# A change to a kernel

A Trainium2 kernel in raw Bass. Each change is traced through the code before it is run; then its result is given, and at the end why.

## The inputs

From the reference program:

~~~python
D_MODEL = 1024
BATCH = 1
SEQ = 256
DEPTH = 2
CHUNK = 64
D_MIX = D_MODEL
GM_WIDTH = D_MIX // 2
GM_HEADS = 8
GM_HEAD_DIM = GM_WIDTH // GM_HEADS
GM_BLOCK = 128
SB_WIDTH = D_MIX - GM_WIDTH
SB_HEADS = 8
SB_HEAD_DIM = SB_WIDTH // SB_HEADS
SB_BLOCK = 128
IN_COLS = 2 * GM_WIDTH + 3 * SB_WIDTH
PEER_HEADS = 8
PEER_QUERY_DIM = 256
PEER_HALF = PEER_QUERY_DIM // 2
N_KEYS = 128
N_EXPERTS = N_KEYS * N_KEYS
PEER_TOPK = 16
PEER_BLOCK = 128
ADA_SCALE = 0.5
EPS = 1e-6
N_EVEN = (DEPTH + 1) // 2
N_ODD = DEPTH // 2
D_FF = 2816
FFN_RES = 0.5
NORM_EPS = 1e-6
POOL_WINDOWS = (2, 4, 8, 16)
N_POOL_GROUPS = 4
POOL_WIDTH = D_MODEL // 2
POOL_GROUP = POOL_WIDTH // N_POOL_GROUPS
CONV_WIDTH = D_MODEL // 2
CONV_KERNEL = 31
AB_IN = POOL_WIDTH + 2 * CONV_WIDTH
AB_OUT = POOL_WIDTH + CONV_WIDTH
N_HEADS = 16
HEAD_DIM = 64
ATTN_WIDTH = N_HEADS * HEAD_DIM
N_IDX_HEADS = 8
IDX_DIM = 64
TOPK_MAX = 256
Q_BLOCK = 128
C_IN = sum(C_SPLITS)
REL_BUCKETS = 32
REL_MAX_DIST = 128
def setup_inputs(seed=0):
    out = dict(first_inputs(seed))
    for name, value in second_inputs(seed + 1).items():
        if name != "x":
            out[name + "_2"] = value
    for name, value in third_inputs(seed + 2).items():
        if name != "x":
            out[name + "_3"] = value
    return out
def setup_inputs(seed=0):
    import zlib
    import numpy as np
    out = dict(_drawn_inputs(seed))
    spreads = {}
    factors = {'d_skip_3': 2.758}
    for name, (base, spread) in spreads.items():
        noise = np.random.default_rng([zlib.crc32(name.encode()), seed]).standard_normal(out[name].shape)
        drawn = base * np.exp(spread * noise) if base else spread * noise
        out[name] = __import__('jax').numpy.asarray(drawn.astype(out[name].dtype))
    for name, factor in factors.items():
        out[name] = (out[name] * factor).astype(out[name].dtype)
    return out
~~~

## The kernel

This version passes the check below. Parts that the changes do not touch are left out, as marked.

~~~python
from collections import namedtuple
from contextlib import ExitStack, contextmanager
import math
import numpy as np
import concourse.bass as bass
from concourse import mybir
ALU = mybir.AluOpType
ACT = mybir.ActivationFunctionType
AX = mybir.AxisListType
F32 = mybir.dt.float32
F32R = mybir.dt.float32r
I32 = mybir.dt.int32
U32 = mybir.dt.uint32
P = 128
D = 1024
KT = D // P
SEQ = 256
NB = SEQ // P
HALF = D // 2
RING = 6
SLOT = 2048
BANK = 512
DFF = 2816
FF_COLS = 256
FF_STEPS = DFF // FF_COLS
EPS = 1e-6
# ... lines 27 to 31 left out
SIDE_RING = 6
SIDE_COLS = 1024
SIDE_GROUP = 2
# ... lines 35 to 47 left out
SSM_H = SSM_G * SSM_R
SSM_P = 64
def shape_constants():
    i = np.arange(P)
    eye = np.eye(P)
    before = i[:, None] < i[None, :]
    upto = i[:, None] <= i[None, :]
    strict3 = np.concatenate([before, np.ones((P, P)), before], 1)
    count = np.minimum(np.arange(SEQ)[None] + 1, np.array([2, 4, 8, 16])[:, None])
# ... lines 57 to 64 left out
    parts = {
# ... lines 66 to 75 left out
        "neghalf": np.full((P, 32), -0.5),
        "invcount": np.tile((1.0 / count[:, :16]).reshape(1, -1), (P, 1)),
# ... lines 78 to 80 left out
    for name, a in parts.items():
        where[name] = (at, at + a.shape[1])
        at += a.shape[1]
    return np.concatenate([np.asarray(a, np.float32) for a in parts.values()], 1), where
PARAM_GROUPS = [
    [("norm_mix", 16), ("norm_ffn", 16)],
    [("conv_w_3", 128)],
# ... lines 88 to 94 stand in the diff
    def __init__(self, nc, a):
        self.nc, self.a = nc, a
        self.ctx = ExitStack()
        self.n_stage = 0
    def sb(self, name, shape, dt=F32, ctx=None):
        if ctx is not None:
            name = f"{name}_{self.n_stage}"
        return (ctx or self.ctx).enter_context(self.nc.sbuf_tensor(name, shape, dt))
    def place(self):
        nc = self.nc
        consts, where = shape_constants()
        self.X = self.sb("X", [P, NB, D])
        self.hT = self.sb("hT", [P, KT, SEQ])
        self.ring = self.sb("ring", [P, RING, SLOT])
        self.cst = self.sb("cst", [P, consts.shape[1]])
# ... lines 110 to 112 left out
        self.ident = table("ident")
        self.anti = table("anti")
        self.upto = table("upto")
        self.after = table("after")
# ... lines 117 to 122 left out
        self.neghalf = table("neghalf")
        self.invcount = table("invcount")
        self.onehot = table("onehot")
        self.prm = self.sb("prm", [P, len(PARAM_GROUPS), P])
        self.ms = self.sb("ms", [P, NB])
        self.rstd = self.sb("rstd", [P, NB])
        self.mu = self.sb("mu", [P, NB])
        self.negmu = self.sb("negmu", [P, NB])
        self.xn = self.sb("xn", [P, NB, D])
        self.cact = self.sb("cact", [P, KT])
        self.first_mod = self.sb("first_mod", [P, 2 * KT])
        self.mod = self.sb("mod", [P, 48])
        self.modA = self.sb("modA", [P, 2, KT])
        self.gate = self.sb("gate", [P, 2, D])
        self.PS = self.ctx.enter_context(nc.psum_tensor("PS", [P, 8, BANK], F32))
        self.banks = [[nc.alloc_semaphore(f"stage{b}_{i}") for i in range(24)] for b in range(2)]
        self.w_landed = [nc.alloc_semaphore(f"w_landed{i}") for i in range(RING)]
        self.w_used = nc.alloc_semaphore("w_used")
        self.side_landed = [nc.alloc_semaphore(f"ada_landed{i}") for i in range(SIDE_RING)]
        self.side_used = nc.alloc_semaphore("ada_used")
        self.u_landed = [nc.alloc_semaphore(f"u_landed{i}") for i in range(URING)]
        self.v_landed = [nc.alloc_semaphore(f"v_landed{i}") for i in range(VRING)]
        self.u_used = nc.alloc_semaphore("u_used")
        self.v_used = nc.alloc_semaphore("v_used")
        self.gain_landed = nc.alloc_semaphore("gain_landed")
        self.gains = 0
    def col(self, name, j=0):
        for g, rows in enumerate(PARAM_GROUPS):
            at = 0
            for n, count in rows:
                if n == name:
                    return self.prm[:, g, at + j:at + count]
                at += count
        raise KeyError(name)
    def plan(self):
        a = self.a
        def lin(w, jobs):
            out = []
            for cols in jobs:
                cols = [cols] if isinstance(cols, tuple) else cols
                width = sum(n for _, n in cols)
                for g in range(w.shape[0] // 512):
                    rows = w[g * 512:(g + 1) * 512, :].rearrange("(k p) n -> p k n", p=P)
# ... lines 166 to 198 left out
        stages += [("ffn1_3", ffn(a["ffn1_w_gate_3"], a["ffn1_w_up_3"], a["ffn1_w_down_3"])),
                   ("ssm_in", lin(w3, [(6144, 32)] + [(2048 + c, 512) for c in range(0, 4096, 512)])),
                   ("ssm_z", lin(w3, full(2048) + [(6176 + c, 512) for c in range(0, 3072, 512)])),
                   ("ssm_out", lin(a["w_ssm_out_3"], full(D))),
                   ("att_out", lin(w3, [(9248 + c, 512) for c in range(0, 2048, 512)]) + lin(a["w_att_out_3"], full(D))),
                   ("mix3_out", lin(a["w_o_3"], full(D))),
# ... lines 205 to 209 left out
        self.landed_at, total = [], [0] * RING
        for n, chunk in enumerate(self.chunks):
            total[n % RING] += 16 * (len(chunk[1]) if chunk[0] == "lin" else 1)
            self.landed_at.append(total[n % RING])
        self.issued = self.taken = 0
    def load_weights(self, sp, name, side=None, hold=None, ahead=RING):
        end = self.chunk_end.get(name, self.taken)
        last = min(len(self.chunks), end + ahead)
        side_last = min(self.side_end, self.side_taken + side + SIDE_RING) if side is not None else self.side_issued
        side_first, first = self.side_issued, self.issued
        for n in range(first, last):
            due = side_last if name == "ahead" else side_first + -(-(side_last - side_first) * 3 * (n - first + 1) // (2 * (last - first)))
            self.load_side(sp, min(due, side_last))
            if hold and n == end:
                sp.wait_ge(*hold)
            if n >= RING:
                sp.wait_ge(self.w_used, n - RING + 1)
            slot = self.ring[:, n % RING, :]
            kind, what = self.chunks[n]
            if kind == "lin":
                for at, w, width, src in what:
                    dst = slot[:, 0:4 * width].rearrange("p (k n) -> p k n", k=4)[:, :, at:at + w]
                    sp.dma_start(dst, src).then_inc(self.w_landed[n % RING], 16)
            else:
                dst = slot.rearrange("p (k n) -> p k n", k=2)
                sp.dma_start(dst, what).then_inc(self.w_landed[n % RING], 16)
        self.load_side(sp, side_last)
        self.issued = max(first, last)
    def plan_side(self):
        order = [(0, 0), (0, 1), (0, 2), (1, 0), (1, 1), (1, 2)]
        self.side_chunks = [(l, g, k, h) for l, g in order for k in range(KT) for h in range(SIDE_GROUP)]
        self.side_issued = self.side_taken = self.side_end = 0
    def load_side(self, sp, upto):
        for n in range(self.side_issued, upto):
            if n >= SIDE_RING:
                sp.wait_ge(self.side_used, n - SIDE_RING + 1)
            l, g, k, h = self.side_chunks[n]
            c = (SIDE_GROUP * g + h) * SIDE_COLS
            sp.dma_start(self.side_ring[:, n % SIDE_RING, :],
                         self.a["ada_w"][l, k * P:(k + 1) * P, c:c + SIDE_COLS]).then_inc(self.side_landed[n % SIDE_RING], 16)
        self.side_issued = max(self.side_issued, upto)
    def sum_side(self, ve, count):
        for n in range(self.side_taken, self.side_taken + count):
            l, g, k, h = self.side_chunks[n]
            ve.wait_ge(self.side_landed[n % SIDE_RING], 16 * (n // SIDE_RING + 1))
            slot, acc, c = self.side_ring[:, n % SIDE_RING, :], self.side_acc[:, SIDE_GROUP * g + h, :], self.cact[:, k:k + 1]
            if k == 0:
                self.nc.vector.tensor_scalar(acc, slot, c, None, ALU.mult).then_inc(self.side_used, 1)
            else:
                self.nc.vector.scalar_tensor_tensor(acc, slot, c, acc, ALU.mult, ALU.add).then_inc(self.side_used, 1)
            if h == SIDE_GROUP - 1:
                self.nc.vector.drain()
        self.side_taken += count
    def sum_columns(self, out, v):
        for k in range(KT):
            ins = self.nc.tensor.matmul(out[:, k:k + 1], self.side_acc[:, v, k * P:(k + 1) * P], self.ones[:, 0:1],
                                        start=True, stop=True, skip_group_check=True)
        return ins
# ... lines 268 to 282 left out
    def stage(self, names, weights=None, side=None, hold=None, ahead=RING):
# ... lines 284 to 291 left out
            def _(pool):
                nc.gpsimd.sem_clear(range(other[0].num, other[-1].num + 1))
            if weights or side is not None:
                @block.sync
                def _(sp):
                    self.load_weights(sp, weights, side, hold, 2 if hold else ahead)
            yield block, namedtuple("StageSemaphores", names)(*mine[:len(names)])
    def norm_vector(self, ve, S, scale, shift, between=None):
        nc = self.nc
        for b in range(NB):
            nc.vector.tensor_tensor_reduce(self.xn[:, b, :], self.X[:, b, :], self.X[:, b, :], 1.0 / D, EPS,
                                           ALU.mult, ALU.add, self.ms[:, b:b + 1])
        nc.vector.drain().then_inc(S.n_ms, 1)
        if between:
            between()
        ve.wait_ge(S.n_rstd, 1)
        for b in range(NB):
            nc.vector.tensor_scalar(self.xn[:, b, :], self.X[:, b, :], self.rstd[:, b:b + 1], None,
                                    ALU.mult).then_inc(S.n_xn, 1)
        self.evacuate_tiles(ve, nc.vector, S, 1, scale, shift)
    def norm_gpsimd(self, pool, S):
        pool.wait_ge(S.n_ms, 1)
        self.nc.gpsimd.tensor_tensor(self.rstd[:], self.ms[:], self.neghalf[:, 0:NB], ALU.pow).then_inc(S.n_rstd, 1)
    def keep_clock(self, bank, count):
        for _ in range(count):
            self.nc.tensor.matmul(self.PS[:, bank, 0:P], self.ones, self.ident, start=True, stop=True, skip_group_check=True)
    def norm_tensor(self, pe, S, src=None, lead=17, pause=4, bank=2):
        nc = self.nc
        self.keep_clock(bank, lead)
        for b in range(NB):
            pe.wait_ge(S.n_xn, b + 1)
            for g in range(2):
                for j in range(4):
                    k = 4 * g + j
                    ins = nc.tensor.transpose(self.PS[:, 4 + 2 * b + g, j * P:(j + 1) * P],
# ... lines 327 to 336 stand in the diff
                    src = self.PS[:, 4 + 2 * b + g, j * P:(j + 1) * P]
                    bias = shift[:, k:k + 1] if shift is not None else 0.0
                    if odd:
                        if shift is None:
                            ins = ops.tensor_scalar(out, src, scale[:, k:k + 1], None, ALU.mult)
                        else:
                            ins = ops.tensor_scalar(out, src, scale[:, k:k + 1], bias, ALU.mult, ALU.add)
                    elif shift is None:
                        ins = ops.activation(out, src, ACT.Copy, scale=scale[:, k:k + 1])
                    else:
                        ins = ops.activation(out, src, ACT.Identity, bias=bias, scale=scale[:, k:k + 1])
                ins.then_inc(first if first is not None and b == 0 else S.n_hT, 1)
    def norm_scalar(self, act, S, scale, shift):
        self.evacuate_tiles(act, self.nc.scalar, S, 0, scale, shift)
    N_HT = 4
    def project(self, pe, S, jobs, actT, kts, first=0):
        nc = self.nc
        for j, (kind, w) in enumerate(jobs, first):
            pair = 2 * (j % 2)
            if j >= 2:
                pe.wait_ge((S.p_free0, S.p_free1)[j % 2], 2 * (j // 2))
# ... lines 358 to 374 left out
        self.half_slots, self.ahead, self.plain = slots, 0, ()
# ... lines 376 to 381 left out
    def weights_hi(self, act, S, first, last):
        for n in range(self.base + first, self.base + last):
# ... lines 384 to 388 left out
            self.nc.scalar.copy(self.w_hi_ring[:, i, :], self.ring[:, n % RING, :]).then_inc(S.w_hi, 1)
# ... lines 390 to 395 left out
    def tokens_hi(self, act, S, hh):
        act.drain()
        for g in range(2):
            if g == 1:
                act.wait_ge(S.n_hT, self.N_HT)
            self.nc.scalar.copy(hh[:, 4 * g:4 * g + 4, 0, :], self.hT[:, 4 * g:4 * g + 4, :]).then_inc(S.h_hi, 1)
# ... lines 402 to 407 left out
    def project_halves(self, pe, S, jobs, tok_hi, tok_lo, kts, first=0, ready=None):
        nc = self.nc
        for j, kind in enumerate(jobs, first):
            pair = 2 * (j % 2)
            if j >= 2:
                pe.wait_ge((S.p_free0, S.p_free1)[j % 2], 2 * (j // 2))
            for g in range(kts // 4):
# ... lines 415 to 422 left out
                for kk in range(4):
                    k = 4 * g + kk
                    st, sp = k == 0, k == kts - 1
                    if kind == "T":
                        for b in range(NB):
# ... lines 428 to 430 left out
                            ins = nc.tensor.matmul(out, tok_lo[:, k, tok], w_hi[:, kk, :], start=False, stop=sp, skip_group_check=True)
                    else:
                        for t in range(4):
                            out, col = self.PS[:, pair + t // 2, (t % 2) * SEQ:(t % 2 + 1) * SEQ], slice(t * P, (t + 1) * P)
                            nc.tensor.matmul(out, w_hi[:, kk, col], tok_hi[:, k, :], start=(st and t % 2 == 0), stop=False, skip_group_check=True)
                            nc.tensor.matmul(out, w_hi[:, kk, col], tok_lo[:, k, :], start=False, stop=False, skip_group_check=True)
                            ins = nc.tensor.matmul(out, w_lo[:, kk, col], tok_hi[:, k, :], start=False, stop=sp, skip_group_check=True)
                ins.then_inc(self.w_used, 1)
    def leave(self, eng, j, per=2):
        eng.wait_ge(self.w_used, self.base + (j + 1) * per)
    def bank(self, j, e):
# ... lines 442 to 504 stand in the diff
                "n_ms n_rstd n_tr hT_hi hT_split first_hi first_lo w_hi w_lo silu_done hid_ready hid_turned hid_hi hid_lo first_out l_mu l_ms l_var l_rstd", name) as (block, S):
            silu = self.sb("silu_gate", [P, NB, FF_COLS], ctx=ctx)
            hid = self.sb("hidden", [P, NB, FF_COLS], ctx=ctx)
            hidT_hi = self.sb("hiddenT_hi", [P, 2, SEQ], F32R, ctx=ctx)
            hidT_lo = self.sb("hiddenT_lo", [P, 2, SEQ], F32R, ctx=ctx)
            hT_hi = self.sb("hT_hi", [P, KT, SEQ], F32R, ctx=ctx)
            hT_lo = self.sb("hT_lo", [P, KT, SEQ], F32R, ctx=ctx)
# ... lines 512 to 514 left out
            if layer_norm:
                lnp = self.sb("ln_params", [P, 2, D], ctx=ctx)
                ln_landed = nc.alloc_semaphore("ln_landed_" + name)
            base = self.taken
            last = 3 * FF_STEPS - 1
# ... lines 520 to 522 left out
            def count(n, i, per):
# ... lines 524 to 531 left out
            def up(pe, c, i, parity, half, head=False):
                pe.wait_ge(*((S.first_lo, 1) if c == 0 else (S.w_lo, count(c + 1, i, 3 * WINDOWS))))
# ... lines 534 to 544 left out
            def turn(pe, s, i, parity):
                pe.wait_ge(S.hid_ready, count(s + 1, i, WINDOWS))
# ... lines 547 to 551 left out
            def down(pe, s, c, i, first=False):
                pe.wait_ge(S.w_lo, count(c + 1, i, 3 * WINDOWS))
                pe.wait_ge(*((S.hid_hi, s + 1) if c == last else (S.hid_lo, count(s + 1, i, WINDOWS))))
# ... lines 555 to 572 left out
            def _(pe):
# ... lines 574 to 579 left out
                for g in range(2):
                    for b in range(NB):
# ... lines 582 to 585 left out
                        ins.then_inc(S.n_tr, 1)
# ... lines 587 to 761 left out
            def _(pool):
                if layer_norm:
                    self.layer_norm_gpsimd(pool, S)
                else:
                    self.norm_gpsimd(pool, S)
    def copy_tiles(self, eng, copy, S, odd):
        for b in range(NB):
            eng.wait_ge(S.n_tr, 2 * b + odd + 1)
            copy(self.hT[:, 4 * odd:4 * odd + 4, b * P:(b + 1) * P],
                 self.PS[:, 4 + 2 * b + odd, :].rearrange("p (k n) -> p k n", k=4)).then_inc(S.n_hT, 1)
# ... lines 772 to 777 left out
    def layer_norm_gpsimd(self, pool, S):
        nc = self.nc
        for b in range(NB):
            pool.wait_ge(S.l_var, b + 1)
            nc.gpsimd.tensor_tensor(self.rstd[:, b:b + 1], self.mu[:, b:b + 1], self.neghalf[:, b:b + 1], ALU.pow).then_inc(S.l_rstd, 1)
    def layer_norm_center(self, lnp, b):
        self.nc.vector.scalar_tensor_tensor(self.xn[:, b, :], self.X[:, b, :], self.negmu[:, b:b + 1], lnp[:, 0, :], ALU.add, ALU.mult)
    def layer_norm_variance(self, ve, S, b):
        ve.wait_ge(S.l_ms, b + 1)
        self.nc.vector.tensor_scalar(self.mu[:, b:b + 1], self.ms[:, b:b + 1], 1.0 / D, LN_EPS, ALU.mult, ALU.add).then_inc(S.l_var, 1)
# ... lines 788 to 793 left out
    def final_norm(self, lead):
        nc = self.nc
        with self.stage("ms rstd done") as (block, S):
            g = self.gate[:, 0, :]
            @block.tensor
            def _(pe):
                self.keep_clock(0, lead)
            @block.vector
            def _(ve):
                for b in range(NB):
                    nc.vector.tensor_tensor_reduce(self.xn[:, b, :], self.X[:, b, :], self.X[:, b, :], 1.0 / D, EPS,
                                                   ALU.mult, ALU.add, self.ms[:, b:b + 1])
                nc.vector.drain().then_inc(S.ms, 1)
                ve.wait_ge(S.rstd, 1)
                ve.wait_ge(self.gain_landed, 16 * self.gains)
                for b in range(NB):
                    nc.vector.scalar_tensor_tensor(self.X[:, b, :], self.X[:, b, :], self.rstd[:, b:b + 1], g,
                                                   ALU.mult, ALU.mult)
            @block.gpsimd
            def _(pool):
                pool.wait_ge(S.ms, 1)
                nc.gpsimd.tensor_tensor(self.rstd[:], self.ms[:], self.neghalf[:, 0:NB], ALU.pow).then_inc(S.rstd, 1)
    def store(self, out):
        nc = self.nc
        stored = nc.alloc_semaphore("stored")
        with self.stage("") as (block, S):
            @block.scalar
            def _(act):
                act.dma_start(out[0].rearrange("(b p) d -> p b d", p=P), self.X[:]).then_inc(stored, 16)
                act.wait_ge(stored, 16)
    def mixer(self, l):
        nc, a = self.nc, self.a
        with ExitStack() as ctx:
            U = self.sb("gelu_u", [P, NB, HALF], ctx=ctx)
            V = self.sb("gelu_v", [P, NB, HALF], ctx=ctx)
            QT = self.sb("stick_qT", [P, 4, SEQ], ctx=ctx)
            KT_ = self.sb("stick_kT", [P, 4, SEQ], ctx=ctx)
            SV = self.sb("stick_v", [P, NB, HALF], ctx=ctx)
            Y = self.sb("mixed", [P, NB, D], ctx=ctx)
            vgain = self.sb("v_gain", [P, HALF], ctx=ctx)
            ws = self.sb("gm_w", [P, HEADS, P], ctx=ctx)
            sq = self.sb("v_squares", [P, NB, HALF], ctx=ctx)
            vms = self.sb("v_ms", [P, NB * HEADS], ctx=ctx)
            vrs = self.sb("v_rstd", [P, NB * HEADS], ctx=ctx)
            v3 = lambda t: t.rearrange("p b (h c) -> p (b h) c", h=HEADS)
            halves = Y[:].rearrange("p b (g n) -> p (b g) n", g=2)
            ms4 = self.sb("group_ms", [P, 4], ctx=ctx)
# ... lines 841 to 852 stand in the diff
                @block.scalar
                def _(act):
                    act.dma_start(vgain[:], a["gm_vnorm"][l].partition_broadcast(P)).then_inc(side, 16)
# ... lines 856 to 862 stand in the diff
                            nc.scalar.activation(dst[:, e, :], self.bank(j, e), ACT.Gelu_apprx_tanh).then_inc(self.freed(S, j), 1)
                    nc.scalar.preload_act_table_set("natural_log_exp_and_others")
                    self.leave(act, 4)
                    for e in range(2):
                        nc.scalar.copy(SV[:, e, :], self.bank(4, e)).then_inc(self.freed(S, 4), 1)
                @block.vector
                def _(ve):
                    nc.vector.tensor_tensor(self.mod[:, 0:2 * KT], self.first_mod[:], bias[:, 0:2 * KT], ALU.add)
# ... lines 871 to 877 stand in the diff
                        self.sum_side(ve, count)
                        left -= count
                        self.leave(ve, j)
                        for e in range(2):
                            nc.vector.tensor_scalar(dst[:, 2 * e:2 * e + 2, :].rearrange("p t n -> p (t n)"),
                                                    self.bank(j, e), scale, None, ALU.mult).then_inc(self.freed(S, j), 1)
                        if j == 2:
                            ve.wait_ge(S.p_free1, 2)
                            nc.vector.tensor_tensor(sq[:], V[:], V[:], ALU.mult)
                            nc.vector.drain()
                            nc.vector.tensor_reduce(vms[:], v3(sq[:]), AX.X, ALU.add)
                            nc.vector.drain()
                            nc.vector.tensor_scalar(vms[:], vms[:], 1.0 / 64, EPS, ALU.mult, ALU.add).then_inc(S.v_ms, 1)
                        else:
                            ve.wait_ge(S.v_rstd, 1)
                            nc.vector.tensor_tensor(v3(V[:]), v3(V[:]), vrs[:].unsqueeze(2).to_broadcast([P, NB * HEADS, 64]), ALU.mult)
                            nc.vector.drain()
                            ve.wait_ge(side, 64)
                            nc.vector.tensor_tensor(V[:], V[:], vgain[:].unsqueeze(1).to_broadcast([P, NB, HALF]), ALU.mult)
# ... lines 897 to 903 stand in the diff
                            side=0 if l == 0 else None) as (block, S):
                wT = self.sb("gm_wT", [P, HEADS, P], ctx=inner)
                W3 = 3 * P
                AHEAD = 4
                z_banks = (0, 1, 6, 7)
                ab = self.sb("stick_abs", [P, AHEAD, W3], ctx=inner)
                sp = self.sb("stick_softplus", [P, AHEAD, W3], ctx=inner)
# ... lines 911 to 914 left out
                def _(pe):
# ... lines 916 to 926 left out
                    def sums(h):
# ... lines 928 to 930 left out
                        nc.tensor.matmul(Z[:, P:SEQ], self.ones, lk[:, SEQ:W3], start=False, stop=True,
                                         skip_group_check=True).then_inc(S.summed, 1)
# ... lines 933 to 941 left out
                    self.sum_columns(self.PS[:, 4, 0:KT], 3).then_inc(S.column3, 1)
                    for h in range(HEADS):
                        sums(h)
                        if h == 0:
                            pe.wait_ge(S.column3, 2)
                            pe.wait_ge(side, 64)
# ... lines 948 to 963 left out
                    self.sum_columns(self.PS[:, 0, 0:KT], 4).then_inc(S.column4, 1)
# ... lines 965 to 967 left out
                def _(act):
                    def log_keep(h):
# ... lines 970 to 975 left out
                        nc.scalar.activation(sp[:, i, :], sp[:, i, :], ACT.Ln, bias=1.0).then_inc(S.sp, 1)
# ... lines 977 to 1044 left out
            with self.stage("n_ms n_rstd n_xn n_tr n_hT p_free0 p_free1 summed columns spread gates", f"mix_out{l}",
                            side=group if l == 0 else None) as (block, S):
# ... lines 1047 to 1064 left out
                def _(act):
                    act.wait_ge(S.n_xn, 1)
                    self.norm_scalar(act, S, gains[:], None)
                    if l == 0:
                        act.wait_ge(S.columns, 1)
                        nc.scalar.copy(self.first_mod[:], self.PS[:, 4, 0:2 * KT])
# ... lines 1071 to 1096 left out
                def _(pool):
                    pool.wait_ge(S.n_ms, 1)
                    nc.gpsimd.tensor_tensor(rs4[:], ms4[:], self.neghalf[:, 0:4], ALU.pow).then_inc(S.n_rstd, 1)
# ... lines 1100 to 1116 left out
    def peer(self, l):
        nc, a = self.nc, self.a
        with ExitStack() as ctx:
# ... lines 1120 to 1125 left out
            side = nc.alloc_semaphore(f"peer_side{l}")
# ... lines 1127 to 1152 left out
            def columns(p):
# ... lines 1154 to 1157 left out
            summed = [n for n in range(slots) if n not in tail]
# ... lines 1159 to 1185 left out
            def pairs(ve, S, p):
# ... lines 1187 to 1233 left out
            with self.stage(
# ... lines 1235 to 1237 left out
                QT = self.sb("peer_qT", [P, 2, LISTS, SEQ], ctx=ctx)
# ... lines 1239 to 1245 left out
                shift = self.mod[:, 3 * KT:4 * KT]
# ... lines 1247 to 1315 left out
                def _(act):
# ... lines 1317 to 1353 left out
                    for p, (b, h, heads) in enumerate(work):
# ... lines 1355 to 1360 left out
                        for n in range(start[p], start[p] + TOPK * heads):
                            if n not in tail:
# ... lines 1363 to 1365 left out
                                ins = nc.scalar.activation(diag[:, r % NDIAG, :], self.ident, ACT.Copy,
                                                           scale=wts[:, column(n):column(n) + 1])
# ... lines 1368 to 1489 left out
    def pool_conv(self):
        nc, a = self.nc, self.a
        PAD = KERN - 1
        with ExitStack() as ctx:
# ... lines 1494 to 1501 left out
            side = nc.alloc_semaphore("pool_w_landed")
# ... lines 1503 to 1508 left out
                def _(pe):
                    self.norm_tensor(pe, S, lead=23, pause=11)
                    self.project_halves(pe, S, ["F"] * 3, hh[:, :, 0, :], hh[:, :, 1, :], KT, ready=S.h_lo)
                    self.keep_clock(7, 9)
                @block.scalar
                def _(act):
                    act.dma_start(pw[:], a["pool_w_2"][0].rearrange("g c d -> c g d")).then_inc(side, 16)
                    self.weights_hi(act, S, 0, 2)
                    self.norm_scalar(act, S, gain, None)
                    self.tokens_hi(act, S, hh)
                    self.weights_hi(act, S, 2, 6)
                    self.leave(act, 2)
                    for e in range(2):
                        nc.scalar.activation(sig[:, 2 * e:2 * e + 2, :].rearrange("p t n -> p (t n)"), self.bank(2, e),
                                             ACT.Sigmoid).then_inc(S.sig, 1)
# ... lines 1524 to 1540 left out
                def _(pool):
                    self.norm_gpsimd(pool, S)
            with self.stage("diag conv_pe pool_in pool_mm pool_out mean_mm centred var_mm c_var c_rstd c_diag c_spread zn conv_out sq w_hi w_lo y_pool y_hi y_conv") as (block, S):
# ... lines 1544 to 1551 left out
                sq = sig
# ... lines 1553 to 1611 left out
                def _(ve):
# ... lines 1613 to 1638 left out
                    scale = self.col("pool_scale_2")
# ... lines 1640 to 1664 left out
                def _(pool):
                    pool.wait_ge(S.c_var, 1)
                    nc.gpsimd.tensor_tensor(self.rstd[:], self.ms[:], self.neghalf[:, 0:NB], ALU.pow).then_inc(S.c_rstd, 1)
            self.output_projection("ab_out", YT_hi, YT_lo, 2)
    def output_projection(self, name, YT_hi, YT_lo, ahead):
        self.ahead = ahead
        with self.stage("p_free0 p_free1 w_hi w_lo", name) as (block, S):
            @block.tensor
            def _(pe):
                self.project_halves(pe, S, ["T"] * 2, YT_hi, YT_lo, KT)
            @block.scalar
            def _(act):
                self.weights_hi(act, S, self.ahead, 4)
            @block.vector
            def _(ve):
                self.weights_lo(ve, S, self.ahead, 4)
                self.plain_residual(ve, S)
    def attention(self, block, S, ctx, heads, dh, QT, KT_, V, mask, bias, YT_hi, YT_lo):
        nc = self.nc
        W3 = 3 * P
        AHEAD = 4
# ... lines 1686 to 1692 left out
        def rows(h):
# ... lines 1694 to 1769 left out
        def _(act):
# ... lines 1771 to 1776 left out
            def turned(h):
# ... lines 1778 to 1794 left out
    def sparse_attention(self):
# ... lines 1796 to 1798 left out
        with ExitStack() as ctx:
            QT = self.sb("dsa_qT", [P, KT, SEQ], ctx=ctx)
            KT_ = self.sb("dsa_kT", [P, KT, SEQ], ctx=ctx)
            V = self.sb("dsa_v", [P, NB, D], ctx=ctx)
# ... lines 1803 to 1810 left out
            side = nc.alloc_semaphore("dsa_side")
# ... lines 1812 to 1814 left out
            with ExitStack() as inner, self.stage(
# ... lines 1816 to 1822 left out
                def _(pe):
# ... lines 1824 to 1829 left out
                    for g in range(2):
                        slot = self.take(pe)[:, 0:4 * 136].rearrange("p (k n) -> p k n", k=4)
                        for kk in range(4):
                            k = 4 * g + kk
                            st, sp = k == 0, k == KT - 1
# ... lines 1835 to 1851 left out
                def _(act):
# ... lines 1853 to 1868 left out
                    for j in (3, 5, 7):
                        self.weights_hi(act, S, 2 * j + 2, 2 * j + 4 if j < 7 else 2 * j + 3)
                        dst = {3: QT[:, 4:8], 5: KT_[:, 4:8], 7: V[:, :, BANK:]}[j]
# ... lines 1872 to 1882 left out
                def _(ve):
# ... lines 1884 to 1895 left out
                    def evacuate(j):
                        dst = {2: QT[:, 0:4], 4: KT_[:, 0:4], 6: V[:, :, 0:BANK]}[j]
# ... lines 1898 to 1947 left out
                def _(pool):
                    self.norm_gpsimd(pool, S)
# ... lines 1950 to 1954 left out
                def _(pe):
                    pe.wait_ge(side, 48)
# ... lines 1957 to 1966 left out
    def hybrid(self):
        nc = self.nc
        with ExitStack() as ctx:
            YS = self.gate
            QT = self.sb("moba_qT", [P, KT, SEQ], ctx=ctx)
            hh = self.sb("tokens_halves", [P, KT, 2, SEQ], F32R, ctx=ctx)
            KT_ = self.xn[:].rearrange("p b (k n) -> p (b k) n", n=SEQ)
            V = self.hT[:].rearrange("p (b k) n -> p b (k n)", b=NB)
# ... lines 1975 to 1977 left out
    def mamba(self, ctx, YS, QT, KT_, V, hh):
        nc, a = self.nc, self.a
        XS = self.sb("ssm_x", [P, NB, SSM_D], ctx=ctx)
        with ExitStack() as scan:
# ... lines 1982 to 1984 left out
            rows = self.sb("ssm_rows", [P, 3, SSM_H], ctx=scan)
            side = nc.alloc_semaphore("ssm_rows_landed")
# ... lines 1987 to 1990 left out
            with ExitStack() as inner, self.stage(
# ... lines 1992 to 2022 left out
                def _(act):
# ... lines 2024 to 2038 left out
                    def silu(i):
# ... lines 2040 to 2042 left out
                    def turned(i):
# ... lines 2044 to 2051 left out
                    for i in range(8):
# ... lines 2053 to 2057 left out
                        for e in range(2):
                            raw = self.bank(i + 1, e).rearrange("p (t n) -> p t n", t=2)
                            nc.scalar.copy(XB[i % 2][:, 2 * e:2 * e + 2, 3:], raw)
                            for t in range(2):
                                c = 4 * i + 2 * e + t
                                ins = nc.scalar.activation(CO[:, c, :], raw[:, t, :], ACT.Identity, bias=bias[:, c:c + 1],
                                                           scale=taps[:, 3, c:c + 1])
# ... lines 2065 to 2139 left out
                def _(pool):
                    for n, (c, g) in enumerate(work):
                        if n >= 2:
                            pool.wait_ge(S.seg, n - 1)
                        for r in range(SSM_R // 2):
                            h = SSM_R * g + r
                            ins = nc.gpsimd.tensor_scalar(lhs[:, n % 2, r, :], self.after, DA[:, c, h:h + 1], None, ALU.mult)
                        ins.then_inc(S.lhs, 1)
# ... lines 2148 to 2250 left out
    def mamba_output(self, ctx, XS, YS, QT, KT_, V, hh):
# ... lines 2252 to 2254 left out
        with ExitStack() as inner, self.stage("p_free0 p_free1 w_hi w_lo z z_used g_ms g_rstd g_y turned scaled out_hi out_lo", "ssm_z") as (block, S):
# ... lines 2256 to 2262 left out
            ZJOBS, QJOBS, KJOBS, AHEAD = 4, 2, 2, 2
# ... lines 2264 to 2288 left out
            def _(act):
# ... lines 2290 to 2303 left out
                for j in range(ZJOBS, VJOB):
                    self.weights_hi(act, S, 2 * j + 2, 2 * j + 4)
                    self.leave(act, j)
                    for e in range(2):
                        t = 4 * (j % 2) + 2 * e
                        dst = (QT if j < ZJOBS + QJOBS else KT_)[:, t:t + 2, :].rearrange("p t n -> p (t n)")
# ... lines 2310 to 2357 left out
            def _(pool):
                pool.wait_ge(S.g_ms, 1)
                nc.gpsimd.tensor_tensor(grs[:], gms[:], self.neghalf[:, 0:NB * SSM_G], ALU.pow).then_inc(S.g_rstd, 1)
        self.ahead = 2
        with self.stage("p_free0 p_free1 w_hi w_lo", "ssm_out") as (block, S):
            @block.tensor
            def _(pe):
                self.project_halves(pe, S, ["T"] * 2, YT_hi, YT_lo, 16)
            @block.scalar
            def _(act):
                self.weights_hi(act, S, self.ahead, 6)
                for j in range(2):
                    self.weights_hi(act, S, 6 + 3 * j, 9 + j)
                    self.leave(act, j, per=4)
                    for e in range(2):
                        nc.scalar.copy(YS[:, e, j * BANK:(j + 1) * BANK], self.bank(j, e)).then_inc(self.freed(S, j), 1)
            @block.vector
            def _(ve):
                self.weights_lo(ve, S, self.ahead, 10)
    def moba(self, ctx, YS, QT, KT_, V, hh):
# ... lines 2378 to 2383 left out
        side = nc.alloc_semaphore("moba_side")
# ... lines 2385 to 2387 left out
        self.ahead = 2
# ... lines 2389 to 2394 left out
            def _(pe):
                self.project_halves(pe, S, ["T"] * 4, hh[:, :, 0, :], hh[:, :, 1, :], KT)
                self.project_halves(pe, S, ["T"] * 2, YT_hi, YT_lo, KT, first=4)
                self.keep_clock(7, 9)
            @block.scalar
            def _(act):
                act.dma_start(bg, a["b_gate_3"].partition_broadcast(P)).then_inc(side, 16)
                act.dma_start(lnp[:, 0, :], a["ln2_g_3"].partition_broadcast(P)).then_inc(side, 16)
                act.dma_start(lnp[:, 1, :], a["ln2_b_3"].partition_broadcast(P)).then_inc(side, 16)
                for i in range(4):
                    self.weights_hi(act, S, 2 * i + 2, 2 * i + 4)
                    act.wait_ge(S.pre, i + 1)
                    nc.scalar.activation(gate(i), gate(i), ACT.Sigmoid).then_inc(S.sig, 1)
                self.weights_hi(act, S, 10, 13)
# ... lines 2409 to 2434 left out
        self.ahead = 1
        with self.stage("n_tr h_hi h_lo p_free0 p_free1 w_hi w_lo l_mu l_ms l_var l_rstd", "mix3_out") as (block, S):
            @block.tensor
            def _(pe):
                for g in range(2):
                    for b in range(NB):
                        for j in range(4):
                            k = 4 * g + j
                            ins = nc.tensor.transpose(self.PS[:, 4 + 2 * b + g, j * P:(j + 1) * P], YA[:, b, k * P:(k + 1) * P], self.ident)
                        ins.then_inc(S.n_tr, 1)
                self.keep_clock(3, 7)
                pe.wait_ge(S.h_lo, 4)
                self.project_halves(pe, S, ["T"] * 2, hh[:, :, 0, :], hh[:, :, 1, :], KT)
                self.keep_clock(7, 36)
            @block.scalar
            def _(act):
                for i in range(4):
                    g, b = i // 2, i % 2
                    act.wait_ge(S.n_tr, i + 1)
                    nc.scalar.copy(hh[:, 4 * g:4 * g + 4, 0, b * P:(b + 1) * P],
                                   self.PS[:, 4 + 2 * b + g, :].rearrange("p (k n) -> p k n", k=4)).then_inc(S.h_hi, 1)
                self.weights_hi(act, S, self.ahead, 4)
                self.layer_norm_scalar(act, S)
# ... lines 2458 to 2488 left out
            def _(pool):
                self.layer_norm_gpsimd(pool, S)
    def build(self, out):
        a = self.a
        with self.ctx:
            self.place()
            self.plan()
            self.plan_side()
            group = KT * SIDE_GROUP
            for l in range(2):
# ... lines 2499 to 2506 stand in the diff
            for l in range(2):
                cols = slice(KT * l, KT * (l + 1))
                self.ffn(f"ffn1_{l}", self.col("ffn1_norm_2")[:, cols])
                if l == 0:
                    self.pool_conv()
                else:
                    self.sparse_attention()
                self.ffn(f"ffn2_{l}", self.col("ffn2_norm_2")[:, cols], gain_next=a["final_norm_2"] if l == 1 else None)
# ... lines 2515 to 2532 left out
~~~

## The check

Each version is built for the chip and then run in the instruction-level simulator with its race detector on. The run must end, and the outputs must be finite and agree with the reference within bounds. A version can fail by a data race, a semaphore race, a deadlock, NaN or inf, wrong values, a read of memory that it has not written, or a refusal by the build. The simulator fills memory that was never written with NaN and refuses most reads of bytes that still belong to an earlier tile.

## Change 1, to the kernel above

~~~diff
--- before.py
+++ after.py
@@ -88,7 +88,7 @@
     [("conv_w_2", KERN * 4)],
     [("gm_bs", 16), ("out_norm_a", 8), ("out_norm_b", 8), ("ffn1_norm_2", 16), ("mix_norm_2", 16),
      ("ffn2_norm_2", 16), ("conv_b_2", 4), ("conv_ln_g_2", 4), ("conv_ln_b_2", 4), ("pool_scale_2", 4)],
-    [("ssm_norm_w_3", 16), ("conv_b_3", 32), ("c", 8)],
+    [("ssm_norm_w_3", 16), ("conv_b_3", 32)],
     [("ada_b", 96)],
 ]
 class Program:
@@ -327,10 +327,11 @@
                                               (src or self.xn)[:, b, k * P:(k + 1) * P], self.ident)
                 ins.then_inc(S.n_tr, 1)
         self.keep_clock(bank, pause)
-    def evacuate_tiles(self, eng, ops, S, odd, scale, shift, first=None):
+    def evacuate_tiles(self, eng, ops, S, odd, scale, shift, first=None, turned=False):
         for b in range(NB):
             for g in (odd,):
-                eng.wait_ge(S.n_tr, 2 * b + g + 1)
+                if not turned:
+                    eng.wait_ge(S.n_tr, 2 * b + g + 1)
                 for j in range(4):
                     k = 4 * g + j
                     out = self.hT[:, k, b * P:(b + 1) * P]
@@ -442,63 +443,79 @@
         return self.PS[:, 2 * (j % 2) + e, :]
     def freed(self, S, j):
         return (S.p_free0, S.p_free1)[j % 2]
-    def load_constants(self):
+    def begin(self):
         nc, a = self.nc, self.a
-        with ExitStack() as ctx, self.stage("rows turned turned_out") as (block, S):
+        group = KT * SIDE_GROUP
+        with ExitStack() as ctx, self.stage("rows turned turned_out silu sq ms rstd xn x_turned summed columns", "ahead", side=group, ahead=2) as (block, S):
             rows = self.sb("param_rows", [P, len(PARAM_GROUPS), P], ctx=ctx)
+            ccol = self.sb("c_columns", [P, KT], ctx=ctx)
+            c_landed = nc.alloc_semaphore("c_landed")
+            x_landed = nc.alloc_semaphore("x_landed")
             loads = nc.alloc_semaphore("const_landed")
-            dmas = [(self.cst[:], a["shape_consts"])] + [
-                (self.X[:], a["x"][0].rearrange("(b p) d -> p b d", p=P))]
-            for g, group in enumerate(PARAM_GROUPS):
+            dmas = [(self.cst[:], a["shape_consts"])]
+            for g, group_rows in enumerate(PARAM_GROUPS):
                 at = 0
-                for name, count in group:
+                for name, count in group_rows:
                     src = a[name]
                     flat = src.rearrange(" ".join("abc"[:len(src.shape)]) + " -> (" + " ".join("abc"[:len(src.shape)]) + ")")
                     dmas.append((rows[at:at + count, g, :], flat.rearrange("(r p) -> r p", p=P)))
                     at += count
-            @block.sync
-            def _(sp):
-                sp.wait_ge(loads, 16 * len(dmas))
-                self.load_side(sp, SIDE_RING)
+            pairs = len(PARAM_GROUPS) // 2
+            @block.scalar
+            def _(act):
+                act.dma_start(ccol[:], a["c"].rearrange("a d -> (a d)").rearrange("(k p) -> p k", p=P)).then_inc(c_landed, 16)
+                act.dma_start(self.X[:], a["x"][0].rearrange("(b p) d -> p b d", p=P)).then_inc(x_landed, 16)
+                nc.scalar.preload_act_table_set("silu_and_others")
+                act.wait_ge(c_landed, 16)
+                nc.scalar.activation(self.cact[:], ccol[:], ACT.Silu).then_inc(S.silu, 1)
+                act.wait_ge(S.rows, 1)
+                for dst, src in dmas:
+                    act.dma_start(dst, src).then_inc(loads, 16)
+                act.wait_ge(x_landed, 16)
+                for b in range(NB):
+                    nc.scalar.activation(self.xn[:, b, :], self.X[:, b, :], ACT.Square, accum_out=self.ms[:, b:b + 1])
+                nc.scalar.drain().then_inc(S.sq, 1)
+                act.wait_ge(S.rstd, 1)
+                for b in range(NB):
+                    nc.scalar.activation(self.xn[:, b, :], self.X[:, b, :], ACT.Copy, scale=self.rstd[:, b:b + 1]).then_inc(S.xn, 1)
+                act.wait_ge(S.columns, 1)
+                nc.scalar.copy(self.first_mod[:], self.PS[:, 3, 0:2 * KT])
             @block.vector
             def _(ve):
                 nc.vector.memset(rows[:], 0.0).then_inc(S.rows, 1)
+                ve.wait_ge(S.silu, 1)
+                self.sum_side(ve, group // 2)
                 ve.wait_ge(S.turned, 1)
-                for g in range(len(PARAM_GROUPS)):
-                    ins = nc.vector.tensor_copy(self.prm[:, g, :], self.PS[:, g, 0:P])
+                for g in range(pairs):
+                    ins = nc.vector.tensor_copy(self.prm[:, 2 * g:2 * g + 2, :].rearrange("p g n -> p (g n)"), self.PS[:, g, 0:2 * P])
                 ins.then_inc(S.turned_out, 1)
-            @block.scalar
-            def _(act):
-                act.wait_ge(S.rows, 1)
-                for dst, src in dmas:
-                    act.dma_start(dst, src).then_inc(loads, 16)
-                act.wait_ge(loads, 16 * len(dmas))
+                self.sum_side(ve, group // 2)
+                nc.vector.drain().then_inc(S.summed, 1)
+            @block.gpsimd
+            def _(pool):
+                pool.wait_ge(S.sq, 1)
+                nc.gpsimd.tensor_scalar(self.ms[:], self.ms[:], 1.0 / D, EPS, ALU.mult, ALU.add)
+                nc.gpsimd.drain()
+                pool.wait_ge(loads, 16 * len(dmas))
+                nc.gpsimd.tensor_tensor(self.rstd[:], self.ms[:], self.neghalf[:, 0:NB], ALU.pow).then_inc(S.rstd, 1)
             @block.tensor
             def _(pe):
                 pe.wait_ge(loads, 16 * len(dmas))
                 for g in range(len(PARAM_GROUPS)):
-                    ins = nc.tensor.transpose(self.PS[:, g, 0:P], rows[:, g, :], self.ident)
+                    ins = nc.tensor.transpose(self.PS[:, g // 2, (g % 2) * P:(g % 2 + 1) * P], rows[:, g, :], self.ident)
                 ins.then_inc(S.turned, 1)
-    def ada_start(self):
-        nc = self.nc
-        group = KT * SIDE_GROUP
-        with self.stage("silu summed columns", "ahead", side=group) as (block, S):
-            @block.scalar
-            def _(act):
-                nc.scalar.activation(self.cact[:], self.col("c"), ACT.Silu).then_inc(S.silu, 1)
-                act.wait_ge(S.columns, 1)
-                nc.scalar.copy(self.first_mod[:], self.PS[:, 0, 0:2 * KT])
-            @block.vector
-            def _(ve):
-                ve.wait_ge(S.silu, 1)
-                self.sum_side(ve, group)
-                nc.vector.drain().then_inc(S.summed, 1)
-            @block.tensor
-            def _(pe):
+                for b in range(NB):
+                    pe.wait_ge(S.xn, b + 1)
+                    for k in range(KT):
+                        nc.tensor.transpose(self.PS[:, 4 + 2 * b + k // 4, (k % 4) * P:(k % 4 + 1) * P],
+                                            self.xn[:, b, k * P:(k + 1) * P], self.ident)
+                pe.wait_ge(S.turned_out, 1)
+                pe.wait_ge(self.side_used, group - 4)
+                self.keep_clock(2, 18)
                 pe.wait_ge(S.summed, 1)
-                self.sum_columns(self.PS[:, 0, 0:KT], 0)
-                self.sum_columns(self.PS[:, 0, KT:2 * KT], 1).then_inc(S.columns, 1)
-                self.keep_clock(1, 14)
+                self.sum_columns(self.PS[:, 3, 0:KT], 0)
+                self.sum_columns(self.PS[:, 3, KT:2 * KT], 1).then_inc(S.columns, 1)
+                self.keep_clock(2, 6)
     def ffn(self, name, gain=None, layer_norm=None, after=4, gain_next=None):
         nc = self.nc
         with ExitStack() as ctx, self.stage(
@@ -841,12 +858,15 @@
             side = nc.alloc_semaphore(f"mixer_side{l}")
             group = KT * SIDE_GROUP
             bias = self.col("ada_b")[:, 6 * KT * l:]
-            with self.stage("n_ms n_rstd n_xn n_tr n_hT p_free0 p_free1 v_ms v_rstd", f"mix_in{l}", side=2 * group,
-                            ahead=4) as (block, S):
+            with self.stage("n_ms n_rstd n_xn n_tr n_hT p_free0 p_free1 v_ms v_rstd n_mod", f"mix_in{l}", side=2 * group,
+                            ahead=0) as (block, S):
                 jobs = [("T", 512), ("T", 512), ("F", 512), ("F", 512), ("T", 512)]
                 @block.tensor
                 def _(pe):
-                    self.norm_tensor(pe, S)
+                    if l == 0:
+                        self.keep_clock(2, 12)
+                    else:
+                        self.norm_tensor(pe, S)
                     pe.wait_ge(S.n_hT, self.N_HT)
                     self.project(pe, S, jobs, self.hT, KT)
                     self.keep_clock(4, 6)
@@ -856,7 +876,8 @@
                     act.dma_start(ws[:], a["gm_ws"][l].rearrange("h t s -> t h s")).then_inc(side, 16)
                     for i, v in enumerate((2, 5)):
                         act.dma_start(self.gate[:, i, :], a["ada_b"][l, v * D:(v + 1) * D].partition_broadcast(P)).then_inc(side, 16)
-                    self.norm_scalar(act, S, self.modA[:, 0, :], self.mod[:, 0:KT])
+                    act.wait_ge(S.n_mod, 1)
+                    self.evacuate_tiles(act, nc.scalar, S, 0, self.modA[:, 0, :], self.mod[:, 0:KT], turned=(l == 0))
                     for j, dst in enumerate((U, V)):
                         self.leave(act, j)
                         for e in range(2):
@@ -871,7 +892,11 @@
                     nc.vector.drain()
                     nc.vector.scalar_tensor_tensor(self.modA[:, 0, :], self.mod[:, KT:2 * KT], 1.0,
                                                    self.col("norm_mix")[:, KT * l:KT * (l + 1)], ALU.add, ALU.mult)
-                    self.norm_vector(ve, S, self.modA[:, 0, :], self.mod[:, 0:KT])
+                    nc.vector.drain().then_inc(S.n_mod, 1)
+                    if l == 0:
+                        self.evacuate_tiles(ve, nc.vector, S, 1, self.modA[:, 0, :], self.mod[:, 0:KT], turned=True)
+                    else:
+                        self.norm_vector(ve, S, self.modA[:, 0, :], self.mod[:, 0:KT])
                     left = 2 * group
                     for j, dst, scale in ((2, QT, 0.125), (3, KT_, 1.0)):
                         count = left * 5 // 8 if j == 2 else left // 2
@@ -897,7 +922,8 @@
                     self.sum_side(ve, left)
                 @block.gpsimd
                 def _(pool):
-                    self.norm_gpsimd(pool, S)
+                    if l == 1:
+                        self.norm_gpsimd(pool, S)
                     pool.wait_ge(S.v_ms, 1)
                     nc.gpsimd.tensor_tensor(vrs[:], vms[:], self.neghalf[:, 0:NB * HEADS], ALU.pow).then_inc(S.v_rstd, 1)
             with ExitStack() as inner, self.stage("scores sp keep summed expo att pv wT wT_out gated mixed column3 column4", f"attention{l}",
@@ -2499,8 +2525,7 @@
                 with ExitStack() as ada:
                     self.place_side(ada, (4 - 2 * l) * group)
                     if l == 0:
-                        self.load_constants()
-                        self.ada_start()
+                        self.begin()
                     self.mixer(l)
                 self.peer(l)
             self.final_norm(25)
~~~

### Trace

1. The hunks, in order.
 - `PARAM_GROUPS`: `("c", 8)` leaves the fifth row group, so `rows` has 8 fewer loaded rows there.
 - `evacuate_tiles`: a `turned` flag skips the `S.n_tr` wait.
 - `begin` replaces `load_constants` and `ada_start`. New buffer `ccol`, new semaphores `c_landed` and `x_landed`, stage `"ahead"` with `side=group, ahead=2`. PSUM banks 0-2 (parameters), 3 (columns), 4-7 (x transposed), 2 (clock).
 - `mix_in`: adds `n_mod`, `ahead=4` becomes `ahead=0`. For `l == 0`, `norm_tensor`, `norm_vector` and `norm_gpsimd` drop out.
 - `build` calls `begin`.

2. Parameter banks. `PARAM_GROUPS` has six entries (`norm_mix`, `conv_w_3`, `conv_w_2`, `gm_bs`, `ssm_norm_w_3`, `ada_b`), so `pairs` is 3. Transpose g writes `PS[:, g // 2, (g % 2) * P:...]`: g=0 bank 0 columns 0-127, g=3 bank 1 columns 128-255, g=5 bank 2 columns 128-255. The copies read 256 columns of banks 0, 1, 2 after `S.turned`. All six groups are covered. `keep_clock(2, 18)` overwrites bank 2 only after `pe.wait_ge(S.turned_out, 1)`, which sits on the last copy. Closed.

3. Does `cact` have a writer before `sum_side`? `ccol` is loaded with element k*128+p at [p, k], 16 on `c_landed`; Silu waits for 16 and increments `S.silu`; the vector engine waits for it. The order matches the slices `cact[:, k:k+1]` against `ada_w` rows k*P onward. The source has one element per descriptor, 1024 in all; the Trainium skill calls that slow, and the count is far below 65,535 per engine. Closed.

4. The early norm. Square writes `xn` and accumulates into `ms`; `nc.scalar.drain().then_inc(S.sq, 1)` follows. GpSimd scales `ms`, drains, waits for all constant loads (which bring `neghalf`), and writes `rstd`. ScalarE waits for `S.rstd` and rewrites `xn[:, b, :]` with `S.xn` 1, then 2. The two writes of `xn` by ScalarE are separated by the drain and the round trip through GpSimd. PE transposes wait for `S.xn` b+1. All GpSimd operands are in SBUF. Closed.

5. The first stage's queues. Does `begin` itself end? Sync: name `"ahead"`, `end = self.taken` = 0, `last` = 0+2 = 2, `side_last` = min(64, 0+16+6) = 22, taking `side_end` as 64 from `place_side(ada, (4 - 2 * l) * group)`. Before weight 0, `due` = 22, so side chunks 0-21 are issued; chunk 21 waits `side_used` >= 16. The vector engine sums 8 chunks after `S.silu`, then waits for `S.turned`, which needs only the constants and the PE; then the other 8. `side_used` reaches 16, and weight chunks 0 and 1 go out. The PE's `wait_ge(self.side_used, 12)` comes after `S.turned` and `S.turned_out`, with nothing on the vector engine depending on it. `S.summed`, `S.columns` and the final copy follow. The stage ends with `issued` = 2, `side_issued` = 22, `side_taken` = 16.

6. Transposed x across the stage. Written to bank 4+2b+k//4, column (k%4)*P; read in `evacuate_tiles` from bank 4+2b+g, column j*P with k=4g+j: same place. Until `S.n_hT` reaches 4 (two increments from each of two engines), the PE writes only bank 2 in `mix_in0`. `keep_clock(4, 6)` is after `project`. Scale and shift: ScalarE waits for `S.n_mod`, which sits on the vector drain after `modA`. Closed.

7. Weight supply in `mix_in0`. The prefetch went from six chunks to two; can the sync queue still feed the PE? Jobs: five, each two chunks of 4 k-tiles, as `self.leave(act, 4)` with `per=2` implies, so `chunk_end` is taken as 10. `first` = 2, `last` = 10 with `ahead=0`. `side_first` = 22; `side_last` = min(64, 16+32+6) = 54. `due` for weight n is 22 + ceil(32*3*(n-1)/(2*8)) = 22 + 6(n-1).
 - n=2: side up to 28, the last being chunk 27, waits `side_used` >= 22.
 - n=3: up to 34, waits up to 28.
 - n=4: up to 40, chunk 39 waits 34.
 - n=5: up to 46, chunk 45 waits 40.
 - n=6: up to 52; n=7 to n=9: up to 54.
 These side loads are issued before weight n on the same sync queue.

8. What advances `side_used` there? At entry it is 16. On the vector engine, after the evacuation, `left = 2 * group` = 32 and for j=2 `count = left * 5 // 8` = 20. `self.sum_side(ve, count)` takes chunks 16-35 and raises `side_used` to 36. Next comes `self.leave(ve, j)` with j=2: `wait_ge(self.w_used, 0 + 3 * 2)` = 6. No more side chunks are summed until it passes.

9. What does `w_used` = 6 need? The PE must finish job 2, which takes weight chunks 4 and 5. Sync before chunk 5: side chunk 40 waits 35, chunk 41 waits 36, both met. Chunk 42 waits 42-6+1 = 37. `side_used` stands at 36. So sync stops at side chunk 42, weight 5 is never issued, the PE waits on weight 5, the vector engine waits for `w_used` 6, and `side_used` stays at 36. That is a closed cycle of sync, PE and vector.

10. Can another path break it? `side_used` is incremented only in `sum_side`, on the vector engine. ScalarE's `leave(act, 0)` and `leave(act, 1)` are met by chunks 0-3 and free the banks for jobs 2 and 3, but load nothing. ScalarE then stops at `leave(act, 4)`. Only `load_weights` is printed as filling the ring here. The earlier version entered with `issued` = 6 from the default `ahead=RING`, so chunks 0-5 were already issued and `w_used` 6 was reachable; that confirms the difference is the change's `ahead=2`. The cycle depends on counts, not timing.

11. Does an unseen line alter the numbers? If `chunk_end` were 14 rather than 10, pacing would differ, but ten chunks follow from the five jobs and `leave` counts. A `side_end` below 54 would contradict the mixer's own sums, 16 + 32 + 16 = 64. Other checks: the added SBUF is `ccol`, 32 bytes per partition in a stage context; two semaphores are added.

12. Ranking. Everything in `begin` closes. In `mix_in0` the sync queue blocks at side chunk 42 on every schedule, ahead of any output. The forecast is a deadlock among sync, PE and vector engine in the first mixer stage.

Verdict before the run: it deadlocks (chance of passing: 4 in 100).

### Result

The version was refused by the build.

~~~text
ValueError: Your last dimension for in_c_dram ap.ap=[[1, 128], [128, 8]] isn't contiguous! This results in O(n) DMAs for 1 element each. Fix or silence with `dma_start(..., allow_slow_non_contiguous=True)` or `with nc.allow_non_contiguous_dma(reason=...)`, which add [1, 1] padding
  line 2556, in kernel: Program(nc, args).build(out)
  line 2528, in build: self.begin()
  line 464, in begin: @block.scalar
  line 466, in _: act.dma_start(ccol[:], a["c"].rearrange("a d -> (a d)").rearrange("(k p) -> p k", p=P)).then_inc(c_landed, 16)
~~~

## Trying a fix

The build refuses the load of `ccol`: `(k p) -> p k` gives [[1, 128], [128, 8]], whose last dimension steps 128 elements, so every descriptor carries one element. Change 1 introduced that line. Without an allowance for slow transfers, a repair must fill `cact` contiguously without waiting for `ident`. `(p k) -> p k` gives each partition 8 adjacent elements; `load_side` must then bring row 8p+k of `ada_w` to partition p, since `sum_side` and `sum_columns` add over all k and p in any order. A second fault lies behind it, found in steps 7 to 9: with `ahead=0`, side chunk 42 waits for `side_used` 37 before weight 5, while the vector engine stops at 36 for `w_used` 6. Restoring `ahead=4` in `mix_in` slows the side pacing; `begin` keeps `ahead=2`.

~~~diff
--- before.py
+++ after.py
@@ -247,5 +247,5 @@
             c = (SIDE_GROUP * g + h) * SIDE_COLS
             sp.dma_start(self.side_ring[:, n % SIDE_RING, :],
-                         self.a["ada_w"][l, k * P:(k + 1) * P, c:c + SIDE_COLS]).then_inc(self.side_landed[n % SIDE_RING], 16)
+                         self.a["ada_w"][l].rearrange("(p k) n -> p k n", p=P)[:, k, c:c + SIDE_COLS]).then_inc(self.side_landed[n % SIDE_RING], 16)
         self.side_issued = max(self.side_issued, upto)
     def sum_side(self, ve, count):
@@ -464,5 +464,5 @@
             @block.scalar
             def _(act):
-                act.dma_start(ccol[:], a["c"].rearrange("a d -> (a d)").rearrange("(k p) -> p k", p=P)).then_inc(c_landed, 16)
+                act.dma_start(ccol[:], a["c"].rearrange("a d -> (a d)").rearrange("(p k) -> p k", p=P)).then_inc(c_landed, 16)
                 act.dma_start(self.X[:], a["x"][0].rearrange("(b p) d -> p b d", p=P)).then_inc(x_landed, 16)
                 nc.scalar.preload_act_table_set("silu_and_others")
@@ -860,5 +860,5 @@
             bias = self.col("ada_b")[:, 6 * KT * l:]
             with self.stage("n_ms n_rstd n_xn n_tr n_hT p_free0 p_free1 v_ms v_rstd n_mod", f"mix_in{l}", side=2 * group,
-                            ahead=0) as (block, S):
+                            ahead=4) as (block, S):
                 jobs = [("T", 512), ("T", 512), ("F", 512), ("F", 512), ("T", 512)]
                 @block.tensor
~~~

Both sources now end in a contiguous run, 8 and 1024 elements, and the reordered sum pairs each `c` element with its own row. With `last` 14, weight 5 follows side chunk 37, which waits for 32; weights 6 and 7 need at most 36 and 40, below the 36 and 42 then reached; weight 9 needs 48, met by the last sum. The risks are a left-out reader of `cact` that expects the old order, and a race in the new `begin` that the refusal hid. Chance of passing: 80 in 100.

The patched version passed the check.

The run confirms that all three hunks together pass; the patched version was not run on a chip. It tested no hunk alone, so the deadlock behind the refusal is not proven. "below the 36 and 42" is false for weight 6: chunk 41 needs 36 and meets it exactly. "without waiting for `ident`" is no must: `ident` could land early and turn contiguous rows of `c`. The counts with `last` 14 take `chunk_end` as 10 and `side_end` as 64, and both are set in lines left out here. The patch cures the refusal and gives up `ahead=0`.

## Why change 1 failed

The deciding rule is `dma_start`'s own, known from the message: in raw Bass, a source whose last dimension is strided is refused unless slow transfers are explicitly allowed. The Trainium skill's DMA page supports the reason: such a dimension lowers to one descriptor per element, and the advice is to rearrange so that it is contiguous. Before the change, `c` came in as contiguous rows through `PARAM_GROUPS`, and the PE transposed them.

The trace in hindsight. Step 3 went wrong. It saw "one element per descriptor, 1024 in all", treated this only as slow and below 65,535, and closed. It assumed that a legal transfer is one the builder accepts. The row loads `"(r p) -> r p"` followed by a PE transpose avoid exactly that form. Step 12's "Everything in `begin` closes" falls with it.

The deadlock of steps 7 to 10 was not run. Its arithmetic recounts, with `chunk_end` taken as 10. The patched version keeps `ahead=2` in `begin` and passes, so step 10 was wrong to put the cycle on that alone: `ahead=0` in `mix_in` spread the same 32 side chunks over 8 weights instead of 12, which moved side chunk 42 in front of weight 5. Even if real, the deadlock comes after a refusal that leaves no program.

To carry over. When a change in raw Bass adds a DMA whose source is rearranged or sliced with a step, write out its [step, count] pairs: a last dimension with step above 1 and count above 1, with no allowance for slow transfers, is refused by this builder. One descriptor per element is a reason to suspect a refusal, beyond the cost.
